# A change to a kernel

A Trainium2 kernel in Tile for eight cores. Each change is traced through the code before it is run; then its result is given, and at the end why.

## The inputs

From the reference program:

~~~python
D_MODEL = 1024
BATCH = 1
SEQ = 1024
DEPTH = 1
CHUNK = 64
Q_BLOCK = 128
A_HEADS = 8
A_HEAD_DIM = 64
A_WIDTH = A_HEADS * A_HEAD_DIM
KV_LATENT = 128
IDX_HEADS = 8
IDX_DIM = 64
TOPK_MAX = 256
B_HEADS = 8
B_HEAD_DIM = 64
B_WIDTH = B_HEADS * B_HEAD_DIM
W_LORA = 64
A_LORA = 64
G_LORA = 128
D_FF = 4 * D_MODEL
RMS_EPS = 1e-6
GN_EPS = 64e-5
N_IN_A = A_WIDTH + KV_LATENT + IDX_HEADS * IDX_DIM + IDX_DIM + IDX_HEADS
N_IN_B = 3 * B_WIDTH + W_LORA + A_LORA + G_LORA
N_IN = N_IN_A + N_IN_B
MIX_WIDTH = A_WIDTH + B_WIDTH
kernel_name = 'hybrid_dsa_rwkv7_adaln_block'
_first_inputs = setup_float32
~~~

The reference program's inputs, by name, type and shape, before any split over the cores:

~~~text
x: bfloat16 [1, 1024, 1024]
c: bfloat16 [1, 1024]
w_ada: bfloat16 [1, 1024, 6144]
b_ada: bfloat16 [1, 6144]
g_mix: bfloat16 [1, 1024]
g_ffn: bfloat16 [1, 1024]
w_in: bfloat16 [1, 1024, 3016]
g_q: bfloat16 [1, 64]
g_k: bfloat16 [1, 64]
g_kv: bfloat16 [1, 128]
w_uk: bfloat16 [1, 128, 8, 64]
w_uv: bfloat16 [1, 128, 8, 64]
mu_shift: bfloat16 [1, 1792]
w0: bfloat16 [1, 512]
w2: bfloat16 [1, 64, 512]
a0: bfloat16 [1, 512]
a2: bfloat16 [1, 64, 512]
g2: bfloat16 [1, 128, 512]
k_k: bfloat16 [1, 512]
k_a: bfloat16 [1, 512]
r_k: bfloat16 [1, 8, 64]
ln_w: bfloat16 [1, 512]
ln_b: bfloat16 [1, 512]
w_out: bfloat16 [1, 1024, 1024]
w_ff1: bfloat16 [1, 1024, 4096]
w_ff2: bfloat16 [1, 4096, 1024]
~~~

## The kernel

This version passes the check below. Parts that the changes do not touch are left out, as marked.

~~~python
import numpy as np
import ml_dtypes
import concourse.bass as bass
from concourse import mybir
BF = mybir.dt.bfloat16
F32 = mybir.dt.float32
ALU = mybir.AluOpType
ACTF = mybir.ActivationFunctionType
AX = mybir.AxisListType
CORES = ("core_a", "core_b", "hbm")
G8 = [list(range(8))]
NA = 1224
NIT1, NIT2 = 9, 10
DEC = float(np.exp(-0.5))
def input_shard_spec():
    c8 = CORES
    return {
        "x": (None, c8, None),
        "c": (None, c8),
        "w_ada": (None, c8, None),
        "w0": (None, c8),
        "a0": (None, c8),
# ... lines 23 to 30 left out
    }
def _consts():
    p = np.arange(128)
    ident = np.eye(128)
# ... lines 35 to 60 left out
class Arena:
    def __init__(self, pool, size):
        self.pool, self.live, self.size, self.peak = pool, [], size, 0
    def reserve(self, nbytes, lo=0):
        nbytes = (nbytes + 31) // 32 * 32
        at = lo
        for o, n in sorted(self.live):
            if at + nbytes <= o:
                break
            at = max(at, o + n)
        assert at + nbytes <= self.size, (at, nbytes, sorted(self.live))
        self.live.append((at, nbytes))
        self.peak = max(self.peak, at + nbytes)
        return at, nbytes
    def fits(self, nbytes):
        at = 0
        for o, n in sorted(self.live):
            if at + nbytes <= o:
                return True
            at = max(at, o + n)
        return at + nbytes <= self.size
    def t(self, shape, dt, name, bufs=1, group=None, lo=0):
        n = 1
        for d in shape[1:]:
            n *= d
        r = Ring(self, shape, dt, name, bufs, self.reserve(((n * (4 if dt == F32 else 2)) + 31) // 32 * 32 * bufs, lo))
        if group is not None:
            group.append(r)
        return r if bufs > 1 else r.new()
    def free(self, group):
        for r in group:
            self.live.remove(r.span)
        group.clear()
class Ring:
    def __init__(self, arena, shape, dt, name, bufs, span):
        self.a, self.shape, self.dt, self.name, self.bufs, self.span, self.k = arena, shape, dt, name, bufs, span, 0
    def new(self):
        self.k += 1
        return self.a.pool.tile(list(self.shape), self.dt, name="%s_%d" % (self.name, self.k), tag=self.name,
                                bufs=self.bufs, offset=self.span[0])
def kernel(tc, ins, outs):
    nc = tc.nc
    V, S, T, P, SY = nc.vector, nc.scalar, nc.tensor, nc.gpsimd, nc.sync
# ... lines 104 to 108 left out
    pid = SY.partition_id()
    def bc(ap, n, axis=None):
        sh = list(ap.shape)
        if axis is None:
            return ap.unsqueeze(len(sh)).broadcast_to(sh + [n])
        return ap.unsqueeze(axis).broadcast_to(sh[:axis] + [n] + sh[axis:])
    def dep(inst, on):
        tc.add_manual_dep(
            inst.ins, on.ins.name,
            mybir.DependencyInfo(mybir.DependencyClass.Sync, mybir.DependencyReason.DATA),
            reason="prefetch pacing",
        )
    from contextlib import ExitStack
    with ExitStack() as es:
# ... lines 123 to 125 left out
        def ps(name, dt=F32, tag="a"):
            return pps.tile([128, 512 if dt == F32 else 1024], dt, name=name, tag="ps" + tag, bufs={"a": 3, "b": 4, "l": 1}[tag])
        def psb(name, dt=F32):
            return ps(name, dt, "b")
        AK = []
        ident = ar.t([128, 128], BF, "ident")
# ... lines 132 to 167 left out
        S.dma_start(out=wada[:], in_=ins["w_ada"][0, :, 0:2048])
# ... lines 169 to 175 left out
        AM = cbt[:, 0:256].rearrange("p (a f) -> p a f", a=4)
        LM = cbt[:, 256:640].rearrange("p (l f) -> p l f", l=6)
        BLK = cbt[:, 640:768]
        SCAN = cbt[:, 768:1280]
        IDC = cbt[:, 1280:1344]
# ... lines 181 to 184 left out
        V.memset(nh[:], -0.5)
        def rsqp(o, tmp, i, scale, n):
            V.tensor_scalar(tmp, i, scale, 1e-6, ALU.mult, ALU.add)
            P.tensor_tensor(out=o, in0=tmp, in1=nh[:, 0:n], op=ALU.pow)
        def rsq(o, tmp, i, scale, eps):
            S.activation(tmp, i, ACTF.Ln, scale=scale, bias=cst[:, eps:eps + 1])
            S.activation(o, tmp, ACTF.Exp, scale=-0.5)
# ... lines 192 to 197 left out
        V.tensor_tensor(out=sil[:, 2:3], in0=cvec[:], in1=sil[:, 3:4], op=ALU.mult)
        V.tensor_copy(silh[:, 0:1], sil[:, 2:3])
        V.tensor_tensor(out=silh[:, 1:2], in0=sil[:, 2:3], in1=silh[:, 0:1], op=ALU.subtract)
        V.tensor_copy(identf[:], ident[:])
        vecs = ar.t([128, 64], F32, "vecs", group=H)
        def ada(lo, hi, nm, w, tag="a"):
            n = hi - lo
            pm = ps("pm" + nm, tag=tag)
# ... lines 206 to 251 left out
        V.tensor_tensor(out=xr[:], in0=pxT[:].rearrange("p (j t) -> p j t", j=8), in1=bc(rb[:], 8, 1), op=ALU.mult)
        s1 = ar.t([128, 8], F32, "s1", group=H)
        V.scalar_tensor_tensor(out=s1[:], in0=modf[:, 8:16], scalar=1.0, in1=gvec[:, 0:8], op0=ALU.add, op1=ALU.mult)
# ... lines 255 to 271 left out
        dep(SY.dma_start(out=lor[0:64, 0, :], in_=ins["w2"][0]), hhi_i)
        dep(SY.dma_start(out=lor[64:128, 0, :], in_=ins["a2"][0]), hhi_i)
        dep(SY.dma_start(out=lor[:, 1, :], in_=ins["g2"][0]), hhi_i)
        dep(SY.dma_start(out=wA[:, :, 640:1152], in_=w_in[:, :, 640:1152]), hhi_i)
        dep(SY.dma_start(out=gqk[:, 0, :], in_=ins["g_q"][0].partition_broadcast(128)), hhi_i)
        dep(SY.dma_start(out=gqk[:, 1, :], in_=ins["g_k"][0].partition_broadcast(128)), hhi_i)
        dep(SY.dma_start(out=cbt[:], in_=cb_d[:, :]), hhi_i)
        dep(SY.dma_start(out=wA[:, :, 0:512], in_=w_in[:, :, 0:512]), hhi_i)
        dep(SY.dma_start(out=lnb[:, 0, :], in_=ins["ln_w"][0].partition_broadcast(128)), hhi_i)
        dep(SY.dma_start(out=lnb[:, 1, :], in_=ins["ln_b"][0].partition_broadcast(128)), hhi_i)
        AT = []
# ... lines 283 to 291 left out
        with tc.manual_schedule(engines={mybir.EngineType.PE}):
# ... lines 293 to 299 left out
            k_ = b1t([128, 512], F32, "xk_")
            def rkv(i, X):
                pb_ = psb("prkv%d" % i)
                for hf in range(2):
                    for j in range(8):
                        T.matmul(pb_[64 * hf:64 * hf + 64, :].rearrange("p (r t) -> p r t", r=4), wB[:, j, 64 * i:64 * i + 64],
                                 hall[:, 4 * hf:4 * hf + 4, j, :], start=(j == 0), stop=(j == 7))
                raw = rawR.new()
                V.memset(raw[0:64, 0:1], 0.0)
                S.activation(raw[:, 1:513], pb_[:], ACTF.Copy, scale=par[:, i:i + 1])
                V.tensor_copy(raw[64:128, 0:1], raw[0:64, 512:513])
                V.scalar_tensor_tensor(out=X[:], in0=pb_[:], scalar=der[:, i:i + 1], in1=raw[:, 0:512], op0=ALU.mult, op1=ALU.add)
            def qproj(nm, col, tag="a"):
# ... lines 313 to 330 left out
                E = P if nm == "q" else V
# ... lines 332 to 337 left out
                return q2
            def qtrans(nm, q2, tag="a"):
                for z in range(2):
                    pt = ps("ptq", BF, tag)
                    for h in range(8):
                        T.transpose(pt[:, 128 * h:128 * h + 128], q2[:, z, h, :, :].rearrange("p a f -> p (a f)"), ident[:])
                    S.copy(stk[nm][:, z].rearrange("p h t -> p (h t)"), pt[:])
            def proj(p, lo, hi, n0=0):
                for z, hh in enumerate((hhi, hlo)):
                    for j in range(8):
                        T.matmul(p[:, 0:hi - lo], hh[:, j, :], wA[:, j, lo:hi], start=(j == 0 and z == 0), stop=(j == 7 and z == 1))
# ... lines 349 to 405 left out
            for z in range(2):
                T.transpose(pct[:, 128 * z:128 * z + 128], ck2[:, z, :], ident[:])
            ckT = ar.t([128, 256], BF, "ckT", group=H0)
            V.tensor_copy(ckT[:], pct[:, 0:256])
            pkf = ps("pkf")
            pvf = ps("pvf")
            for z in range(2):
                T.matmul(pkf[:], ckT[:, 128 * z:128 * z + 128], wuk[:], start=(z == 0), stop=(z == 1))
            for z in range(2):
                T.matmul(pvf[:], ckT[:, 128 * z:128 * z + 128], wuv[:], start=(z == 0), stop=(z == 1))
            vown = ar.t([128, 512], BF, "vown", group=H0)
            S.copy(vown[:], pvf[:])
            sq = ar.t([128, 8, 64], F32, "sq", group=H)
            S.activation(sq[:].rearrange("p h d -> p (h d)"), pkf[:], ACTF.Square)
# ... lines 420 to 422 left out
            kn = ar.t([128, 8, 64], F32, "kn", group=H0)
            V.tensor_tensor(out=kn[:], in0=pkf[:].rearrange("p (h d) -> p h d", h=8), in1=bc(rk_[:, 2, :], 64), op=ALU.mult)
            kn2 = ar.t([128, 8, 2, 64], BF, "kn2", group=H0)
            S.copy(kn2[:, :, 0, :], kn[:])
            V.tensor_tensor(out=kn2[:, :, 1, :], in0=kn[:], in1=kn2[:, :, 0, :], op=ALU.subtract)
            ppar = ps("ppar")
            dep(V.tensor_copy(prd[:, 0, :], prow[0:8, :]), ki_i)
            dep(V.tensor_copy(prd[:, 1, :], prow[0:8, :]), ki_i)
            T.matmul(ppar[:, 0:8], prd[:].rearrange("p a f -> p (a f)"), ident[0:8, 0:8], start=True, stop=True)
            V.tensor_copy(par[:, 0:8], ppar[:, 0:8])
            V.tensor_scalar(der[:, 0:3], par[:, 0:3], -1.0, 1.0, ALU.mult, ALU.add)
# ... lines 434 to 442 left out
            S.activation(sqk[:], k_[:], ACTF.Square, scale=par[:, 5:6])
            pss = psb("pss")
            T.matmul(pss[:], BLK, sqk[:], start=True, stop=True)
            inv = b1t([128, 512], F32, "inv")
            V.tensor_scalar(inv[:], pss[:], 1e-24, None, ALU.max)
# ... lines 448 to 450 left out
            V.scalar_tensor_tensor(out=kkn[:], in0=k_[:], scalar=par[:, 5:6], in1=inv[:], op0=ALU.mult, op1=ALU.mult)
            pkT = ps("pkT", BF)
            for h in range(8):
                T.transpose(pkT[:, 128 * h:128 * h + 128], kn2[:, h, :, :].rearrange("p a f -> p (a f)"), ident[:])
            kT = ar.t([128, 1024], BF, "kT", group=H0)
            kT_i = S.copy(kT[:], pkT[:])
            dep(SY.dma_start(out=wadab[:], in_=ins["w_ada"][0, :, 2048:6144]), kT_i)
            with tc.collective(replica_groups=G8, shared_outs=[kiall[:], kall[:], vall[:]], sems=3) as cc:
                r0, r1, r2 = cc.sems
# ... lines 460 to 468 left out
            rkv(2, v_)
            pw = psb("pw")
            pa = psb("pa")
            for hf in range(2):
                T.matmul(pw[64 * hf:64 * hf + 64, :].rearrange("p (r t) -> p r t", r=4), lor[0:64, 0, :], lall[0:64, 4 * hf:4 * hf + 4, 0, :], start=True, stop=True)
            for hf in range(2):
                T.matmul(pa[64 * hf:64 * hf + 64, :].rearrange("p (r t) -> p r t", r=4), lor[64:128, 0, :], lall[64:128, 4 * hf:4 * hf + 4, 0, :], start=True, stop=True)
            ld = b1t([128, 512], F32, "ld")
            t0 = S.activation(ld[:], pw[:], ACTF.Tanh, bias=der[:, 5:6], scale=0.5)
            dep(t0, ln_last)
            V.tensor_scalar(ld[:], ld[:], -0.5 * DEC, -0.5 * DEC, ALU.mult, ALU.add)
            tha = b1t([128, 512], F32, "tha")
# ... lines 481 to 490 left out
            E1p = b1t([128, 512], F32, "E1p")
            eC = bpt([128, 8], F32, "eC")
            S.activation(E2[:], dd[:], ACTF.Exp, scale=-1.0)
            S.activation(E1p[:], dp[:], ACTF.Exp)
            S.activation(E1[:], dd[:], ACTF.Exp)
            S.activation(eC[:], cs3[:, :, 63], ACTF.Exp)
            KR = bpt([128, 4, 2, 128], BF, "KR")
            kb = bpt([128, 512], BF, "kb")
            bb = bpt([128, 512], BF, "bb")
            rk2 = bpt([128, 512], BF, "rk2")
            t1 = b1t([128, 512], F32, "t1")
            t2 = b1t([128, 512], F32, "t2")
            v4 = lambda a: a.rearrange("p (b t) -> p b t", b=4)
            V.tensor_scalar(t1[:], tha[:], der[:, 8:9], der[:, 9:10], ALU.mult, ALU.add)
            V.tensor_tensor(out=t1[:], in0=t1[:], in1=k_[:], op=ALU.mult)
            V.tensor_scalar(t2[:], tha[:], 0.5, 0.5, ALU.mult, ALU.add)
            P.tensor_tensor(out=rk2[:], in0=t1[:], in1=r_[:], op=ALU.mult)
            V.tensor_tensor(out=t2[:], in0=t2[:], in1=kkn[:], op=ALU.mult)
            V.tensor_tensor(out=bb[:], in0=t2[:], in1=E2[:], op=ALU.mult)
            V.tensor_tensor(out=KR[:, :, 0, :], in0=v4(kkn[:]), in1=v4(E1p[:]), op=ALU.mult)
            V.tensor_tensor(out=KR[:, :, 1, :], in0=v4(r_[:]), in1=v4(E1[:]), op=ALU.mult)
            V.tensor_tensor(out=kb[:], in0=t1[:], in1=E2[:], op=ALU.mult)
            qtrans("i", qi2)
        last_proj = V.memset(cst[:, 5:6], 0.0)
        ar.free(BE)
        ar.free(B1)
        QS = (slice(0, 64), slice(64, 128))
        At = bpt([128, 8, 4, 64], BF, "At")
        AmL = bpt([128, 8, 6, 64], BF, "AmL")
        for hf in range(2):
            hs = QS[hf]
            for pr in range(2):
                pA = psb("pA")
                pAv = pA[:].rearrange("p (b a t) -> p b a t", b=2, a=4)
                for bl in range(2):
                    b = 2 * pr + bl
                    for c in range(2):
                        ts = slice(128 * b + 64 * c, 128 * b + 64 * c + 64)
                        rhs = KR[hs, b, :, 64 * c:64 * c + 64]
                        T.matmul(pAv[QS[c], bl, 0:2, :], bb[hs, ts], rhs, start=True, stop=True)
                        T.matmul(pAv[QS[c], bl, 2:4, :], kb[hs, ts], rhs, start=True, stop=True)
                bs2 = slice(4 * hf + 2 * pr, 4 * hf + 2 * pr + 2)
                V.tensor_tensor(out=At[:, bs2], in0=pAv, in1=bc(AM, 2, 1), op=ALU.mult)
                for blk in range(4 * hf + 2 * pr, 4 * hf + 2 * pr + 2):
                    V.tensor_tensor(out=AmL[:, blk], in0=bc(At[:, blk, 0, :], 6, 1), in1=LM, op=ALU.mult)
        P.iota(iot[:], pattern=[[1, 1024]], base=0, channel_multiplier=0, allow_small_or_imprecise_dtypes=True)
        dep(S.activation(dist[:], iot[:], ACTF.Abs, bias=tabt[:, 0:1]), kT_i)
        V.tensor_scalar(iot[:], iot[:], tabt[:, 1:2], 1e30, ALU.is_ge, ALU.mult)
        qT = stk["i"]
        V.scalar_tensor_tensor(out=wab[:, 0, :], in0=widx[:], scalar=-1.0, in1=widx[:], op0=ALU.mult, op1=ALU.max)
        V.tensor_scalar(wab[:, 1, :], widx[:], 0.0, 2.0, ALU.is_ge, ALU.mult)
        V.tensor_scalar(wab[:, 1, :], wab[:, 1, :], -1.0, None, ALU.add)
        for h in range(8):
            dep(V.tensor_scalar(dgs[:, h, :], ident[:], wab[:, 1, h:h + 1], None, ALU.mult), kT_i)
        bs_ = ar.t([128, 16], F32, "bs_", group=AT)
        stp = ar.t([128, 24], F32, "stp", group=AT)
        stm = ar.t([128, 24], F32, "stm", group=AT)
        for half in range(2):
            psc = ps("psc", tag="l")
            for h in range(8):
                pr_ = ps("prel")
                for z in range(2):
                    T.matmul(pr_[:].rearrange("p (r t) -> p r t", r=4), qT[:, z, h, :], kiall[:, 4 * half:4 * half + 4, :], start=(z == 0), stop=(z == 1))
                rl = rlbR.new()
                if h % 2:
                    V.tensor_scalar(rl[:], pr_[:], 0.0, wab[:, 0, h:h + 1], ALU.max, ALU.mult)
                else:
                    S.activation(rl[:], pr_[:], ACTF.Relu, scale=wab[:, 0, h:h + 1])
                T.matmul(psc[:], dgs[:, h, :], rl[:], start=(h == 0), stop=(h == 7))
            hs = slice(512 * half, 512 * half + 512)
            jk = relR.new()
            V.tensor_tensor_reduce(out=jk[:, 0:512], in0=psc[:], in1=iot[:, hs], scale=1.0, scalar=-3e38, op0=ALU.subtract, op1=ALU.max, accum_out=bs_[:, 8 + half:9 + half])
            V.tensor_tensor_reduce(out=sc[:, hs], in0=psc[:], in1=iot[:, hs], scale=1.0, scalar=3e38, op0=ALU.add, op1=ALU.min, accum_out=bs_[:, 10 + half:11 + half])
        V.tensor_tensor(out=bs_[:, 0:1], in0=bs_[:, 8:9], in1=bs_[:, 9:10], op=ALU.max)
        V.tensor_tensor(out=bs_[:, 1:2], in0=bs_[:, 10:11], in1=bs_[:, 11:12], op=ALU.min)
        V.tensor_tensor(out=bs_[:, 2:3], in0=bs_[:, 0:1], in1=bs_[:, 1:2], op=ALU.subtract)
        V.tensor_scalar(bs_[:, 7:8], bs_[:, 0:1], bs_[:, 1:2], -0.5, ALU.add, ALU.mult)
        V.tensor_scalar(stp[:], tabt[:, 10:34], bs_[:, 2:3], None, ALU.mult)
        V.tensor_scalar(stm[:], tabt[:, 34:58], bs_[:, 2:3], None, ALU.mult)
        tok = bpt([128, 4, 4, 2, 64], BF, "tok")
        for pi, pair in enumerate(((0, 1), (2, 3))):
            pt = psb("pt%d" % pi, BF)
            for z, wh in enumerate(pair):
                for b in range(4):
                    src = (KR[:, b, 0, :], kb[:, 128 * b:128 * b + 128], bb[:, 128 * b:128 * b + 128], v_[:, 128 * b:128 * b + 128])[wh]
                    T.transpose(pt[:, 512 * z + 128 * b:512 * z + 128 * b + 128], src, ident[:])
            if pi == 0:
                S.copy(tok[:, 0:2].rearrange("p w b h f -> p (w b h f)"), pt[:])
            else:
                S.activation(tok[:, 2].rearrange("p b h f -> p (b h f)"), pt[:, 0:512], ACTF.Copy, scale=-1.0)
                S.copy(tok[:, 3].rearrange("p b h f -> p (b h f)"), pt[:, 512:1024])
        qq2 = qproj("q", 0, "l")
        ada(16, 48, "b", wadab, "l")
        qtrans("q", qq2, "l")
        ar.free(H)
        pbR = ar.t([128, 1024], BF, "pb", bufs=2, group=AT)
        pTR = ar.t([128, 8, 128], BF, "pT", bufs=2, group=AT)
        den = ar.t([128, 5, 8], F32, "den", group=AT)
        gt1b = ar.t([128, 1024], F32, "gt1b")
# ... lines 590 to 592 left out
        V.tensor_tensor(out=modh[:, 1, :], in0=modf[:], in1=modh[:, 0, :], op=ALU.subtract)
        for gi, (dst, base) in enumerate(((gt1b, 16), (gt2b, 40))):
            for half in range(2):
                pgb = ps("pgb", tag="l")
                for j in range(4):
                    jj = base + 4 * half + j
                    for z in range(2):
                        T.matmul(pgb[:, 128 * j:128 * j + 128], modh[:, z, jj:jj + 1].broadcast_to([128, 128]), ident[:], start=(z == 0), stop=(z == 1))
                S.copy(dst[:, 512 * half:512 * half + 512], pgb[:])
        V.scalar_tensor_tensor(out=s2[:], in0=modf[:, 32:40], scalar=1.0, in1=gvec[:, 8:16], op0=ALU.add, op1=ALU.mult)
        cnt, tpn, inc = bs_[:, 3:4], bs_[:, 4:5], bs_[:, 5:6]
        tp = bs_[:, 6:7]
        it = 0
        for stage, nit in enumerate((NIT1, NIT2)):
            if stage == 0:
                V.memset(tp, 0.0)
            else:
                V.tensor_tensor(out=bs_[:, 7:8], in0=bs_[:, 7:8], in1=tp, op=ALU.subtract)
                V.memset(tp, 0.0)
            S.activation(d[:, 0:512], sc[:, 0:512], ACTF.Identity, bias=bs_[:, 7:8])
            V.tensor_scalar(d[:, 512:1024], sc[:, 512:1024], bs_[:, 7:8], None, ALU.add)
            for _ in range(nit):
                V.tensor_tensor(out=tpn, in0=tp, in1=stp[:, it:it + 1], op=ALU.add)
                V.tensor_scalar(cj[:], d[:], tp, 0.0, ALU.is_gt, ALU.add, accum_out=cnt)
                V.scalar_tensor_tensor(out=inc, in0=cnt, scalar=768.5, in1=stm[:, it:it + 1], op0=ALU.is_le, op1=ALU.mult)
                V.tensor_tensor(out=tp, in0=tpn, in1=inc, op=ALU.add)
                it += 1
        V.tensor_tensor(out=tp, in0=tp, in1=tabt[:, 58:59], op=ALU.max)
        wchunk = []
        w1d = ins["w_ff1"][0].rearrange("(j p) f -> p j f", p=128)
        w2d = ins["w_ff2"][0].rearrange("(k p) d -> p k d", p=128)
        wod = ins["w_out"][0].rearrange("(j p) d -> p j d", p=128)
        wchunk += [("o", i, wod[:, :, 512 * i:512 * i + 512], [128, 8, 512]) for i in range(2)]
        wchunk += [("1", i, w1d[:, :, 512 * i:512 * i + 512], [128, 8, 512]) for i in range(8)]
        wchunk += [("2", i, w2d[:, 8 * (i % 4):8 * (i % 4) + 8, 512 * (i // 4):512 * (i // 4) + 512], [128, 8, 512]) for i in range(8)]
        wt = {}
        WO, W1, W2 = [], [], []
        def load_w(n, after=None):
            for _ in range(n):
                kind, i, src, shape = wchunk[0]
                if not ar.fits(8192):
                    break
                wchunk.pop(0)
                t = ar.t(shape, BF, "w%s%d" % (kind, i), group={"o": WO, "1": W1, "2": W2}[kind])
                d = SY.dma_start(out=t[:], in_=src)
                if after is not None:
                    dep(d, after)
                wt[kind, i] = t
        load_w(2, last_proj)
        Yt = [None, None]
        PmR = bpt([128, 4, 64], BF, "Pm", bufs=3)
        XnR = bpt([128, 4, 64], BF, "Xn", bufs=4)
        YnR = bpt([128, 4, 64], BF, "Yn", bufs=5)
        XY = [None, None]
        f4 = lambda a: a.rearrange("p b t -> p (b t)")
        def mm4(po, lhs, rhs, eye=False):
            for b in range(4):
                for c in range(2):
                    o = po[QS[c], 64 * b:64 * b + 64]
                    if eye:
                        T.matmul(o, ident[QS[c], 64 * c:64 * c + 64], IDC[QS[c], :], start=True, stop=False)
                    T.matmul(o, lhs(b)[QS[c]], rhs(b)[QS[c]], start=not eye, stop=True)
        for g in range(2):
            pX = psb("pX")
            mm4(pX, lambda b: AmL[:, 4 * g + b, 0, :], lambda b: IDC, True)
            X = XnR.new()
            S.copy(f4(X[:]), pX[:, 0:256])
            Y = YnR.new()
            V.tensor_tensor(out=Y[:], in0=AmL[:, 4 * g:4 * g + 4, 0, :], in1=bc(IDC, 4, 1), op=ALU.add)
            XY[g] = (X, Y)
        for l in range(1, 6):
            Pms = [None, None]
            for g in range(2):
                pP = psb("pP")
                X = XY[g][0]
                mm4(pP, lambda b: AmL[:, 4 * g + b, l, :], lambda b: X[:, b, :], True)
                Pms[g] = PmR.new()
                S.copy(f4(Pms[g][:]), pP[:, 0:256])
            for g in range(2):
                X, Y = XY[g]
                Pm = Pms[g]
                if l < 5:
                    pX = psb("pX")
                    mm4(pX, lambda b: Y[:, b, :], lambda b: Pm[:, b, :])
                    X = XnR.new()
                    S.copy(f4(X[:]), pX[:, 0:256])
                pY = psb("pY")
                mm4(pY, lambda b: Pm[:, b, :], lambda b: Y[:, b, :])
                Yn = YnR.new()
                S.copy(f4(Yn[:]), pY[:, 0:256])
                XY[g] = (X, Yn)
                Yt[g] = Yn
        Zt = bpt([128, 8, 64], BF, "Zt")
        pZ = psb("pZ")
        for blk in range(8):
            hf, b = divmod(blk, 4)
            for c in QS:
                T.matmul(pZ[c, 64 * blk:64 * blk + 64], At[c, blk, 2, :], tok[c, 3, b, hf, :], start=True, stop=True)
        S.copy(Zt[:].rearrange("p b f -> p (b f)"), pZ[:])
        UW = bpt([128, 8, 2, 64], BF, "UW")
        for hf in range(2):
            pU = psb("pU")
            for b in range(4):
                blk = hf * 4 + b
                for c in QS:
                    T.matmul(pU[c, 128 * b:128 * b + 64], Yt[hf][c, b, :], Zt[c, blk, :], start=True, stop=True)
                    T.matmul(pU[c, 128 * b + 64:128 * b + 128], Yt[hf][c, b, :], tok[c, 0, b, hf, :], start=True, stop=True)
            S.copy(UW[:, 4 * hf:4 * hf + 4].rearrange("p b a f -> p (b a f)"), pU[:])
        bon = bpt([128, 8], F32, "bon")
        pbn = psb("pbn")
        for b in range(4):
            T.matmul(pbn[:, 2 * b:2 * b + 2], rk2[:, 128 * b:128 * b + 128], rkb[:], start=True, stop=True)
        V.tensor_copy(bon[:].rearrange("p (h b) -> p h b", h=2), pbn[:, 0:8].rearrange("p (b h) -> p h b", h=2))
        pg = psb("pg")
        for blk in range(8):
            T.matmul(pg[:, 64 * blk:64 * blk + 64], lall[:, blk, 1, :], lor[:, 1, :], start=True, stop=True)
        gsb = bpt([128, 8, 64], F32, "gsb")
        S.copy(gsb[:].rearrange("p b f -> p (b f)"), pg[:])
        bv = bpt([128, 8, 64], F32, "bv")
        glw = bpt([128, 8, 64], F32, "glw")
        for hf in range(2):
            P.tensor_tensor(out=bv[:, 4 * hf:4 * hf + 4, :], in0=tok[:, 3, :, hf, :], in1=bc(bon[:, 4 * hf:4 * hf + 4], 64), op=ALU.mult)
        P.tensor_tensor(out=bv[:], in0=bv[:], in1=bc(lnb[:, 1, :], 8, 1), op=ALU.add)
        P.tensor_tensor(out=bv[:], in0=bv[:], in1=gsb[:], op=ALU.mult)
        P.tensor_tensor(out=glw[:], in0=gsb[:], in1=bc(lnb[:, 0, :], 8, 1), op=ALU.mult)
        Msb = bpt([128, 4, 2, 64], BF, "Msb")
        eCv = eC[:].rearrange("p (b q) -> p b q", q=2)
        pQ = [psb("pQ0"), psb("pQ1")]
        for q in range(2):
            for hf in range(2):
                for b in range(4):
                    blk = hf * 4 + b
                    T.matmul(pQ[q][QS[hf], 64 * b:64 * b + 64], UW[QS[q], blk, 1, :], At[QS[q], blk, 1, :], start=True, stop=True)
        Qf = bpt([128, 4, 128], F32, "Qf")
        Qt = bpt([128, 4, 128], BF, "Qt")
        pMG = [psb("pMG0"), psb("pMG1")]
        pO = [psb("pO0"), psb("pO1")]
        for blk in range(8):
            hf, b = divmod(blk, 4)
            for c in QS:
                o = pO[hf][c, 64 * b:64 * b + 64]
                T.matmul(o, At[c, blk, 3, :], tok[c, 3, b, hf, :], start=(b == 0), stop=False)
                lastO = T.matmul(o, At[c, blk, 1, :], UW[c, blk, 0, :], start=False, stop=False)
        for q in (1, 0):
            qs = slice(64 * q, 64 * q + 64)
            for hf in range(2):
                hs = slice(64 * hf, 64 * hf + 64)
                for b in range(4):
                    blk = hf * 4 + b
                    m_ = T.matmul(pMG[q][hs, 64 * b:64 * b + 64], UW[qs, blk, 1, :], tok[qs, 2, b, hf, :], start=True, stop=True)
                    dep(m_, lastO)
                    o = pMG[q][hs, 256 + 64 * b:256 + 64 * b + 64]
                    T.matmul(o, tok[qs, 1, b, hf, :], tok[qs, 3, b, hf, :], start=True, stop=False)
                    T.matmul(o, tok[qs, 2, b, hf, :], UW[qs, blk, 0, :], start=False, stop=True)
        Gh = bpt([128, 8, 64], BF, "Gh")
        Ghv = Gh[:].rearrange("p (b q) f -> p b q f", q=2)
        for q in (1, 0):
            gv = pMG[q][:, 256:512].rearrange("p (b f) -> p b f", b=4)
            S.copy(Ghv[:, :, q, :], gv)
            V.tensor_tensor(out=Msb[:, :, q, :], in0=pMG[q][:, 0:256].rearrange("p (b f) -> p b f", b=4), in1=bc(eCv[:, :, q], 64), op=ALU.mult)
        for q in range(2):
            V.tensor_tensor(out=Qf[:, :, 64 * q:64 * q + 64], in0=pQ[q][:, 0:256].rearrange("p (b t) -> p b t", b=4), in1=KR[:, :, 1, 64 * q:64 * q + 64], op=ALU.add)
        P.tensor_tensor(out=Qt[:].rearrange("p b (q f) -> p (b q) f", q=2), in0=Qf[:].rearrange("p b (q f) -> p (b q) f", q=2), in1=bc(eC[:], 64), op=ALU.mult)
        pS = [psb("pS0"), psb("pS1")]
        Zf = bpt([128, 16, 64], F32, "Zf")
        Zb = bpt([128, 16, 64], BF, "Zb")
        yb = bpt([128, 8, 64], BF, "yb")
        V.tensor_copy(Zb[0:64, 1, :], pMG[0][0:64, 256:320])
        V.tensor_copy(Zf[0:64, 1, :], pMG[0][0:64, 256:320])
        lt = S.preload_act_table_set("natural_log_exp_and_others")
        dep(lt, last_tanh)
        def group_norm(hf):
            bs = slice(4 * hf, 4 * hf + 4)
            Of = bpt([128, 4, 64], F32, "Of%d" % hf)
            gs = bpt([128, 4, 4], F32, "gs%d" % hf)
            pOv = pO[hf][:, 0:256].rearrange("p (b f) -> p b f", b=4)
            V.tensor_reduce(out=gs[:, 0, :], in_=pOv, axis=AX.X, op=ALU.add)
            V.tensor_scalar(gs[:, 1, :], gs[:, 0, :], 1.0 / 64, None, ALU.mult)
            V.tensor_tensor(out=Of[:], in0=pOv, in1=bc(gs[:, 1, :], 64), op=ALU.subtract)
            osq = bpt([128, 4, 64], F32, "osq%d" % hf)
            S.activation(osq[:].rearrange("p b f -> p (b f)"), Of[:].rearrange("p b f -> p (b f)"), ACTF.Square)
            V.tensor_reduce(out=gs[:, 2, :], in_=osq[:], axis=AX.X, op=ALU.add)
            E = V if hf else P
            E.tensor_tensor(out=Of[:], in0=Of[:], in1=glw[:, bs, :], op=ALU.mult)
            dep(S.activation(gs[:, 1, :], gs[:, 2, :], ACTF.Ln, scale=1.0 / 64, bias=cst[:, 2:3]), lt)
            S.activation(gs[:, 3, :], gs[:, 1, :], ACTF.Exp, scale=-0.5)
            E.tensor_tensor(out=Of[:], in0=Of[:], in1=bc(gs[:, 3, :], 64), op=ALU.mult)
            E.tensor_tensor(out=yb[:, bs, :], in0=Of[:], in1=bv[:, bs, :], op=ALU.add)
        for n in range(1, 16):
            hf, ci = divmod(n, 8)
            hs = slice(64 * hf, 64 * hf + 64)
            b, q = divmod(ci, 2)
            qs = slice(64 * q, 64 * q + 64)
            if n < 15:
                o = pS[n % 2][hs, 0:64]
                T.matmul(o, ident[hs, 64 * hf:64 * hf + 64], Gh[hs, ci, :], start=True, stop=False)
                T.matmul(o, Msb[hs, b, q, :], Zb[hs, n, :], start=False, stop=True)
                if ci < 7:
                    V.scalar_tensor_tensor(out=Zb[hs, n + 1, :], in0=Zf[hs, n, :], scalar=eC[hs, ci:ci + 1], in1=o, op0=ALU.mult, op1=ALU.add)
                V.scalar_tensor_tensor(out=Zf[hs, n + 1, :], in0=Zf[hs, n, :], scalar=eC[hs, ci:ci + 1], in1=o, op0=ALU.mult, op1=ALU.add)
                if ci == 7:
                    V.tensor_copy(Zb[64:128, n + 1, :], Zf[0:64, n + 1, :])
                    V.tensor_copy(Zf[64:128, n + 1, :], Zf[0:64, n + 1, :])
            T.matmul(pO[hf][qs, 64 * b:64 * b + 64], Qt[hs, b, 64 * q:64 * q + 64], Zb[hs, n, :], start=False, stop=(ci >= 6))
            if n == 15:
                group_norm(0)
        group_norm(1)
        with tc.collective(replica_groups=G8, shared_outs=[mixB[:]], sems=1) as cc:
            (recv,) = cc.sems
            inc = cc.remote_dma_broadcast_einops(mixB[:], yb[:], remote_sem=recv, rearrange="R p S f -> S p R f")
            cc.wait_inc(recv, inc, acquire=[mixB[:]])
        ar.free(BK)
        load_w(9)
        for half in range(2):
            hs = slice(512 * half, 512 * half + 512)
            V.tensor_scalar(iot[:, hs], d[:, hs], tp, -1e30, ALU.is_gt, ALU.mult)
            V.tensor_tensor(out=dist[:, hs], in0=iot[:, hs], in1=dist[:, hs], op=ALU.subtract)
        qT = stk["q"]
        po = ps("po", tag="l")
        def logits(h):
            lg = relR.new()
            for half in range(2):
                pl = ps("plg")
                hs = slice(512 * half, 512 * half + 512)
                for z in range(2):
                    T.matmul(pl[:].rearrange("p (r t) -> p r t", r=4), qT[:, z, h, :], kall[:, 4 * half:4 * half + 4, 128 * h:128 * h + 128], start=(z == 0), stop=(z == 1))
                V.tensor_tensor_reduce(out=lg[:, hs], in0=pl[:], in1=dist[:, hs], scale=float(2.0 ** -(h + 1)), scalar=-3e38,
                                       op0=ALU.add, op1=ALU.max, accum_out=den[:, half, h:h + 1])
            V.tensor_scalar(den[:, 2, h:h + 1], den[:, 0, h:h + 1], den[:, 1, h:h + 1], -1.0, ALU.max, ALU.mult)
            pb = pbR.new()
            S.activation(pb[:], lg[:], ACTF.Exp, bias=den[:, 2, h:h + 1], accum_out=den[:, 3, h:h + 1])
            return pb
        nxt = logits(0)
        for h in range(8):
            pb = nxt
            if h < 7:
                nxt = logits(h + 1)
            pt = psb("ppT", BF)
            pt2 = psb("ppT2", BF) if h == 7 else pt
            for b in range(8):
                T.transpose((pt2 if b >= 4 else pt)[:, 128 * b:128 * b + 128], pb[:, 128 * b:128 * b + 128], ident[:])
            pT = pTR.new()
            pTf = pT[:].rearrange("p b t -> p (b t)")
            if h == 7:
                S.copy(pTf[:, 0:512], pt[:, 0:512])
                V.tensor_copy(pTf[:, 512:1024], pt2[:, 512:1024])
                pmx = ps("pmx", BF)
                for e in range(4):
                    T.transpose(pmx[:, 128 * e:128 * e + 128], mixB[:, 2 * e:2 * e + 2, :].rearrange("p h d -> p (h d)"), ident[:])
                V.tensor_copy(mixT[:, 4:8].rearrange("p e t -> p (e t)"), pmx[:, 0:512])
                for half in range(2):
                    for e in (4, 5, 6, 7, 0, 1, 2):
                        T.matmul(px[half][:], mixT[:, e, :], wt["o", half][:, e, :], start=(e == 4), stop=False)
            elif h % 2:
                S.copy(pTf, pt[:])
            else:
                V.tensor_copy(pTf, pt[:])
            for b in range(8):
                T.matmul(po[:, 64 * h:64 * h + 64], pT[:, b, :], vall[:, b, 64 * h:64 * h + 64], start=(b == 0), stop=(b == 7))
            if h == 6:
                px = [psb("px0"), psb("px1")]
            if h >= 6:
                pr = slice(0, 6) if h == 6 else slice(6, 8)
                e0, ne = (0, 3) if h == 6 else (3, 1)
                V.reciprocal(den[:, 4, pr], den[:, 3, pr])
                V.tensor_tensor(out=oA[:, pr, :], in0=po[:, 128 * e0:128 * (e0 + ne)].rearrange("p (h d) -> p h d", h=2 * ne), in1=bc(den[:, 4, pr], 64), op=ALU.mult)
                pmx = ps("pmx", BF)
                for e in range(ne):
                    T.transpose(pmx[:, 128 * e:128 * e + 128], oA[:, 2 * (e0 + e):2 * (e0 + e) + 2, :].rearrange("p h d -> p (h d)"), ident[:])
                V.tensor_copy(mixT[:, e0:e0 + ne].rearrange("p e t -> p (e t)"), pmx[:, 0:128 * ne])
        ar.free(AT)
# ... lines 864 to 869 left out
        for half in range(2):
            T.matmul(px[half][:], mixT[:, 3, :], wt["o", half][:, 3, :], start=False, stop=True)
        for half in range(2):
            hs = slice(512 * half, 512 * half + 512)
            V.tensor_tensor(out=x2[:, hs], in0=px[half][:], in1=gt1b[:, hs], op=ALU.mult)
            V.tensor_tensor(out=x2[:, hs], in0=x2[:, hs], in1=x_t[:, hs], op=ALU.add)
            S.activation(xn[:, hs], x2[:, hs], ACTF.Square, accum_out=fs[:, half:half + 1])
        V.tensor_tensor(out=fs[:, 2:3], in0=fs[:, 0:1], in1=fs[:, 1:2], op=ALU.add)
        rsq(fs[:, 4:5], fs[:, 3:4], fs[:, 2:3], 1.0 / 1024, 1)
        for half in range(2):
            hs = slice(512 * half, 512 * half + 512)
            V.tensor_scalar(xn[:, hs], x2[:, hs], fs[:, 4:5], None, ALU.mult)
        h2 = ar.t([128, 8, 128], BF, "h2")
        urR = ar.t([128, 512], BF, "ur", bufs=2)
        ar.free(WO)
        load_w(len(wchunk))
        assert not wchunk
        ob = ar.t([128, 1024], BF, "ob")
        ph2 = [ps("ph2a", BF), psb("ph2b", BF)]
        for j in range(8):
            T.transpose(ph2[j % 2][:, 128 * (j // 2):128 * (j // 2) + 128], xn[:, 128 * j:128 * j + 128], ident[:])
        for j in range(8):
            src = ph2[j % 2][:, 128 * (j // 2):128 * (j // 2) + 128]
            if j % 2:
                S.activation(h2[:, j, :], src, ACTF.Identity, bias=modf[:, 24 + j:25 + j], scale=s2[:, j:j + 1])
            else:
                V.tensor_scalar(h2[:, j, :], src, s2[:, j:j + 1], modf[:, 24 + j:25 + j], ALU.mult, ALU.add)
        for g in range(8):
            pu = ps("pu", tag="ab"[g % 2])
            for f in range(4):
                for j in range(8):
                    T.matmul(pu[:, 128 * f:128 * f + 128], wt["1", g][:, j, 128 * f:128 * f + 128], h2[:, j, :], start=(j == 0), stop=(j == 7))
            ur = urR.new()
            S.activation(ur[:], pu[:], ACTF.Relu)
            V.scalar_tensor_tensor(out=u2[:, 4 * g:4 * g + 4, :].rearrange("p f t -> p (f t)"), in0=pu[:], scalar=0.0, in1=ur[:], op0=ALU.max, op1=ALU.mult)
        ar.free(W1)
        oall = ar.t([128, 2, 8, 512], BF, "oall")
        for half in range(2):
            hs = slice(512 * half, 512 * half + 512)
            pf = ps("pf%d" % half, tag="ab"[half])
            for k in range(32):
                T.matmul(pf[:], u2[:, k, :], wt["2", 4 * half + k // 8][:, k % 8, :], start=(k == 0), stop=(k == 31))
# ... lines 912 to 920 left out
~~~

## The check

Each version is built for the chip and then run in the instruction-level simulator with its race detector on. The run must end, and the outputs must be finite and agree with the reference within bounds. A version can fail by a data race, a semaphore race, a deadlock, NaN or inf, wrong values, a read of memory that it has not written, or a refusal by the build. The simulator fills memory that was never written with NaN and refuses most reads of bytes that still belong to an earlier tile. Tile gives a tile its slot at its first write; tiles of one tag take their slots in the order in which the code first writes them, while other ready work may be reordered; a deadlock over slots is found when the kernel is built.

## Change 1, to the kernel above

~~~diff
--- before.py
+++ after.py
@@ -533,6 +533,49 @@
                 V.tensor_tensor(out=At[:, bs2], in0=pAv, in1=bc(AM, 2, 1), op=ALU.mult)
                 for blk in range(4 * hf + 2 * pr, 4 * hf + 2 * pr + 2):
                     V.tensor_tensor(out=AmL[:, blk], in0=bc(At[:, blk, 0, :], 6, 1), in1=LM, op=ALU.mult)
+        Yt = [None, None]
+        PmR = bpt([128, 4, 64], BF, "Pm", bufs=3)
+        XnR = bpt([128, 4, 64], BF, "Xn", bufs=4)
+        YnR = bpt([128, 4, 64], BF, "Yn", bufs=5)
+        XY = [None, None]
+        f4 = lambda a: a.rearrange("p b t -> p (b t)")
+        def mm4(po, lhs, rhs, eye=False):
+            for b in range(4):
+                for c in range(2):
+                    o = po[QS[c], 64 * b:64 * b + 64]
+                    if eye:
+                        T.matmul(o, ident[QS[c], 64 * c:64 * c + 64], IDC[QS[c], :], start=True, stop=False)
+                    T.matmul(o, lhs(b)[QS[c]], rhs(b)[QS[c]], start=not eye, stop=True)
+        for g in range(2):
+            pX = psb("pX")
+            mm4(pX, lambda b: AmL[:, 4 * g + b, 0, :], lambda b: IDC, True)
+            X = XnR.new()
+            S.copy(f4(X[:]), pX[:, 0:256])
+            Y = YnR.new()
+            V.tensor_tensor(out=Y[:], in0=AmL[:, 4 * g:4 * g + 4, 0, :], in1=bc(IDC, 4, 1), op=ALU.add)
+            XY[g] = (X, Y)
+        for l in range(1, 6):
+            Pms = [None, None]
+            for g in range(2):
+                pP = psb("pP")
+                X = XY[g][0]
+                mm4(pP, lambda b: AmL[:, 4 * g + b, l, :], lambda b: X[:, b, :], True)
+                Pms[g] = PmR.new()
+                S.copy(f4(Pms[g][:]), pP[:, 0:256])
+            for g in range(2):
+                X, Y = XY[g]
+                Pm = Pms[g]
+                if l < 5:
+                    pX = psb("pX")
+                    mm4(pX, lambda b: Y[:, b, :], lambda b: Pm[:, b, :])
+                    X = XnR.new()
+                    S.copy(f4(X[:]), pX[:, 0:256])
+                pY = psb("pY")
+                mm4(pY, lambda b: Pm[:, b, :], lambda b: Y[:, b, :])
+                Yn = YnR.new()
+                S.copy(f4(Yn[:]), pY[:, 0:256])
+                XY[g] = (X, Yn)
+                Yt[g] = Yn
         P.iota(iot[:], pattern=[[1, 1024]], base=0, channel_multiplier=0, allow_small_or_imprecise_dtypes=True)
         dep(S.activation(dist[:], iot[:], ACTF.Abs, bias=tabt[:, 0:1]), kT_i)
         V.tensor_scalar(iot[:], iot[:], tabt[:, 1:2], 1e30, ALU.is_ge, ALU.mult)
@@ -639,49 +682,6 @@
                     dep(d, after)
                 wt[kind, i] = t
         load_w(2, last_proj)
-        Yt = [None, None]
-        PmR = bpt([128, 4, 64], BF, "Pm", bufs=3)
-        XnR = bpt([128, 4, 64], BF, "Xn", bufs=4)
-        YnR = bpt([128, 4, 64], BF, "Yn", bufs=5)
-        XY = [None, None]
-        f4 = lambda a: a.rearrange("p b t -> p (b t)")
-        def mm4(po, lhs, rhs, eye=False):
-            for b in range(4):
-                for c in range(2):
-                    o = po[QS[c], 64 * b:64 * b + 64]
-                    if eye:
-                        T.matmul(o, ident[QS[c], 64 * c:64 * c + 64], IDC[QS[c], :], start=True, stop=False)
-                    T.matmul(o, lhs(b)[QS[c]], rhs(b)[QS[c]], start=not eye, stop=True)
-        for g in range(2):
-            pX = psb("pX")
-            mm4(pX, lambda b: AmL[:, 4 * g + b, 0, :], lambda b: IDC, True)
-            X = XnR.new()
-            S.copy(f4(X[:]), pX[:, 0:256])
-            Y = YnR.new()
-            V.tensor_tensor(out=Y[:], in0=AmL[:, 4 * g:4 * g + 4, 0, :], in1=bc(IDC, 4, 1), op=ALU.add)
-            XY[g] = (X, Y)
-        for l in range(1, 6):
-            Pms = [None, None]
-            for g in range(2):
-                pP = psb("pP")
-                X = XY[g][0]
-                mm4(pP, lambda b: AmL[:, 4 * g + b, l, :], lambda b: X[:, b, :], True)
-                Pms[g] = PmR.new()
-                S.copy(f4(Pms[g][:]), pP[:, 0:256])
-            for g in range(2):
-                X, Y = XY[g]
-                Pm = Pms[g]
-                if l < 5:
-                    pX = psb("pX")
-                    mm4(pX, lambda b: Y[:, b, :], lambda b: Pm[:, b, :])
-                    X = XnR.new()
-                    S.copy(f4(X[:]), pX[:, 0:256])
-                pY = psb("pY")
-                mm4(pY, lambda b: Pm[:, b, :], lambda b: Y[:, b, :])
-                Yn = YnR.new()
-                S.copy(f4(Yn[:]), pY[:, 0:256])
-                XY[g] = (X, Yn)
-                Yt[g] = Yn
         Zt = bpt([128, 8, 64], BF, "Zt")
         pZ = psb("pZ")
         for blk in range(8):
@@ -744,8 +744,9 @@
                     o = pMG[q][hs, 256 + 64 * b:256 + 64 * b + 64]
                     T.matmul(o, tok[qs, 1, b, hf, :], tok[qs, 3, b, hf, :], start=True, stop=False)
                     T.matmul(o, tok[qs, 2, b, hf, :], UW[qs, blk, 0, :], start=False, stop=True)
-        Gh = bpt([128, 8, 64], BF, "Gh")
-        Ghv = Gh[:].rearrange("p (b q) f -> p b q f", q=2)
+        Gh = bpt([128, 8, 2, 64], BF, "Gh")
+        P.memset(Gh[:, :, 1, :], 0.0)
+        Ghv = Gh[:, :, 0, :].rearrange("p (b q) f -> p b q f", q=2)
         for q in (1, 0):
             gv = pMG[q][:, 256:512].rearrange("p (b f) -> p b f", b=4)
             S.copy(Ghv[:, :, q, :], gv)
@@ -754,11 +755,16 @@
             V.tensor_tensor(out=Qf[:, :, 64 * q:64 * q + 64], in0=pQ[q][:, 0:256].rearrange("p (b t) -> p b t", b=4), in1=KR[:, :, 1, 64 * q:64 * q + 64], op=ALU.add)
         P.tensor_tensor(out=Qt[:].rearrange("p b (q f) -> p (b q) f", q=2), in0=Qf[:].rearrange("p b (q f) -> p (b q) f", q=2), in1=bc(eC[:], 64), op=ALU.mult)
         pS = [psb("pS0"), psb("pS1")]
-        Zf = bpt([128, 16, 64], F32, "Zf")
-        Zb = bpt([128, 16, 64], BF, "Zb")
+        Zf = bpt([128, 2, 128], F32, "Zf")
+        Zb = bpt([128, 8, 128], BF, "Zb")
+        Ze = bpt([64, 64], BF, "Ze")
+        Rb = bpt([64, 8, 64], BF, "Rb")
         yb = bpt([128, 8, 64], BF, "yb")
-        V.tensor_copy(Zb[0:64, 1, :], pMG[0][0:64, 256:320])
-        V.tensor_copy(Zf[0:64, 1, :], pMG[0][0:64, 256:320])
+        P.memset(Zb[:, 0, 0:64], 0.0)
+        P.memset(Zf[:, 0, 0:64], 0.0)
+        V.tensor_copy(Zb[:, 0, 64:128], IDC)
+        V.tensor_copy(Zf[:, 0, 64:128], IDC)
+        pR = ps("pR", tag="l")
         lt = S.preload_act_table_set("natural_log_exp_and_others")
         dep(lt, last_tanh)
         def group_norm(hf):
@@ -778,24 +784,31 @@
             S.activation(gs[:, 3, :], gs[:, 1, :], ACTF.Exp, scale=-0.5)
             E.tensor_tensor(out=Of[:], in0=Of[:], in1=bc(gs[:, 3, :], 64), op=ALU.mult)
             E.tensor_tensor(out=yb[:, bs, :], in0=Of[:], in1=bv[:, bs, :], op=ALU.add)
-        for n in range(1, 16):
-            hf, ci = divmod(n, 8)
-            hs = slice(64 * hf, 64 * hf + 64)
+        for ci in range(8):
             b, q = divmod(ci, 2)
-            qs = slice(64 * q, 64 * q + 64)
-            if n < 15:
-                o = pS[n % 2][hs, 0:64]
-                T.matmul(o, ident[hs, 64 * hf:64 * hf + 64], Gh[hs, ci, :], start=True, stop=False)
-                T.matmul(o, Msb[hs, b, q, :], Zb[hs, n, :], start=False, stop=True)
-                if ci < 7:
-                    V.scalar_tensor_tensor(out=Zb[hs, n + 1, :], in0=Zf[hs, n, :], scalar=eC[hs, ci:ci + 1], in1=o, op0=ALU.mult, op1=ALU.add)
-                V.scalar_tensor_tensor(out=Zf[hs, n + 1, :], in0=Zf[hs, n, :], scalar=eC[hs, ci:ci + 1], in1=o, op0=ALU.mult, op1=ALU.add)
-                if ci == 7:
-                    V.tensor_copy(Zb[64:128, n + 1, :], Zf[0:64, n + 1, :])
-                    V.tensor_copy(Zf[64:128, n + 1, :], Zf[0:64, n + 1, :])
-            T.matmul(pO[hf][qs, 64 * b:64 * b + 64], Qt[hs, b, 64 * q:64 * q + 64], Zb[hs, n, :], start=False, stop=(ci >= 6))
-            if n == 15:
-                group_norm(0)
+            qs = QS[q]
+            o = pS[ci % 2]
+            for hf in range(2 if ci < 7 else 1):
+                hs = QS[hf]
+                T.matmul(o[hs, 0:128], ident[hs, 64 * hf:64 * hf + 64], Gh[hs, ci], start=True, stop=False)
+                T.matmul(o[hs, 0:128], Msb[hs, b, q, :], Zb[hs, ci, :], start=False, stop=True)
+            if ci < 7:
+                V.scalar_tensor_tensor(out=Zb[:, ci + 1, :], in0=Zf[:, ci % 2, :], scalar=eC[:, ci:ci + 1], in1=o[:, 0:128], op0=ALU.mult, op1=ALU.add)
+                V.scalar_tensor_tensor(out=Zf[:, (ci + 1) % 2, :], in0=Zf[:, ci % 2, :], scalar=eC[:, ci:ci + 1], in1=o[:, 0:128], op0=ALU.mult, op1=ALU.add)
+            else:
+                V.scalar_tensor_tensor(out=Ze[:], in0=Zf[0:64, ci % 2, 0:64], scalar=eC[0:64, ci:ci + 1], in1=o[0:64, 0:64], op0=ALU.mult, op1=ALU.add)
+            T.matmul(pR[0:64, 64 * ci:64 * ci + 64], Zb[64:128, ci, 64:128], Qt[64:128, b, 64 * q:64 * q + 64], start=True, stop=True)
+            if ci:
+                for hf in range(2):
+                    T.matmul(pO[hf][qs, 64 * b:64 * b + 64], Qt[QS[hf], b, 64 * q:64 * q + 64], Zb[QS[hf], ci, 0:64], start=False, stop=(hf == 0 and ci >= 6))
+            if ci == 5:
+                S.copy(Rb[:, 0:6].rearrange("p n t -> p (n t)"), pR[0:64, 0:384])
+            if ci == 7:
+                S.copy(Rb[:, 6:8].rearrange("p n t -> p (n t)"), pR[0:64, 384:512])
+        for ci in range(8):
+            b, q = divmod(ci, 2)
+            T.matmul(pO[1][QS[q], 64 * b:64 * b + 64], Rb[:, ci, :], Ze[:], start=False, stop=(ci >= 6))
+        group_norm(0)
         group_norm(1)
         with tc.collective(replica_groups=G8, shared_outs=[mixB[:]], sems=1) as cc:
             (recv,) = cc.sems
~~~

### Trace

1. Hunks in order.
   - Hunk 1: the six-level inverse block (`PmR`, `XnR`, `YnR`, `mm4`, both loops) moves up to just after `AmL`. It uses PSUM tag "psb" (4 slots) and rings of 3, 4 and 5 × 512 B.
   - Hunk 2: the old copy of that block goes.
   - Hunk 3: `Gh` becomes [128, 8, 2, 64], with half 1 zeroed by `P.memset`.
   - Hunk 4: `Zf` becomes [128, 2, 128] and `Zb` [128, 8, 128]. `Ze` and `Rb` are new, as is `pR` in tag "psl" (1 slot). Chunk 0 is seeded by memsets and `IDC`.
   - Hunk 5: the 15-step chain becomes 8 steps over both halves, then a correction loop adds `Rb`·`Ze` into `pO[1]`.

2. Hunk 1, inputs. Are the inputs written by the new place? `AmL` is written in the loop just above for all 8 blocks; `ident`, `IDC` and `QS` exist. No name of the block is used between the old place and the new one except locals that are reassigned. `Yt` is read only later, by `pU`.

3. Hunk 1, ring slots. Each level makes 2 `Pm`, 2 `Xn` (for l < 5) and 2 `Yn`. At l=1 `Pm` takes slots 0 and 1, and at l=2 slots 2 and 0; slot 0's old readers are the l=1 products, already issued. `Yn` holds 2 live old plus 2 new within 5. The counts are those of the old place. "psb" tiles are first written here after the four `pA`, and each is emptied by one copy before more are needed, so nothing cyclic appears.

4. Hunk 1, space. The rings need 1536 + 2048 + 2560 = 6144 B earlier, while `H` is still live. `BE` and `B1` are freed just before, and `b1t` holds many 2 KiB tiles. The total cannot be formed, since the allocations of several groups are left out. Later sizes change by −3072 (`Zf`), +1024 (`Gh`), +128 (`Ze`) and +1024 (`Rb`), a net saving.

5. Hunk 3. The copies fill `Gh[:, :, 0, :]` and the memset fills half 1, so all bytes are written before `Gh[hs, ci]` is read. That operand has free shape [2, 64] against an output of 128 columns. The element counts match and both are contiguous; whether the builder demands equal ranks is not shown by the printed lines.

6. Hunk 5, first trip, ci=0. `o = pS[0]`. For hf=0, rows 0–63 write partitions 0–63; for hf=1, rows 64–127 write 64–127. The start flags clear separate quadrants. The DVE forms `Zb[:, 1]` from `Zf` slot 0 and writes `Zf` slot 1. Columns 0:64 give G0; columns 64:128 give the transition matrix, since `Gh` half 1 is zero. `pR[0:64, 0:64]` is Zb-transition^T · Qt, from rows 64–127. The `pO` products are skipped, which is right for a zero state.

7. Middle trip, ci=5, and last, ci=7. At 5, `Zf` slot 1 is read and slot 0 written, and `pR` columns 0:384 are copied to `Rb[:, 0:6]`. The write by ci=6 into the same bank is serialized against that copy by the tile framework. At 7, `Zf` slot 7 % 2 = 1 was written at ci=6, and `Zb[:, 7]` too. Only hf=0 runs, and `Ze` reads `o[0:64, 0:64]`, which it wrote. `Rb[:, 6:8]` is copied from 384:512. Every read has a writer.

8. Is the algebra right? With Z = Φ·Ze + Zlocal, Qt^T·Z = (Φ^T Qt)^T·Ze + Qt^T·Zlocal. `Rb[:, ci]` is Φ^T Qt laid out [i, t], so lhsT `Rb` and rhs `Ze` give [t, f] in `pO[1]`. The ci=0 term has Φ = I. Signs and indices agree; rounding Φ and R to BF16 adds modest error.

9. Tag "psl": `pR` follows `pgb` and precedes `po`. Its last reader is the copy at ci=7, which does not depend on `po`. No cycle closes. The removed pMG copies only release `pMG[0]` sooner for `pS`.

10. Do the accumulations into `pO` keep their bits? Start was set only at b=0; everything later has `start=False`, and the columns were written by the `At` products. The stop flags move to the correction loop for hf=1. Nothing clears the bits in between.

11. Which row tiles write each bank × quadrant? In `pQ`, `pMG`, `pS`, `pZ` and `pU` each quadrant of a bank sees a single row group. `pO` is the exception: the `At[c]` products use rows c, then `Qt[hs]` uses rows hs. In the passing code that switch is separated: `dep(m_, lastO)` is a Sync edge before `pMG`, and every `Zb` comes from `pMG`.

12. The new code switches again. At ci=7, `pO[1][QS[1], 192:256]` is written from rows 64–127 (`Qt[QS[1]]`). The correction at ci=1 writes `pO[1][QS[1], 0:64]` from rows 0–63 (`Rb`, `Ze`), and at ci=7 the very same columns. The Trainium skill's PSUM page says different row tiles may not access one bank at the same time and that software must synchronize them; the collision is an error or silently wrong sums.

13. Does some wait close this? The correction waits for `Ze`, whose semaphore comes from the `Msb` product of ci=7. In code order that product stands before the `pR`, `pO[0]` and `pO[1]` products of ci=7. The wait for `Rb[:, 6:8]` covers `pR` at ci=7, again before the `pO[1]` product. So for QS[0] the last row-64 product (ci=6) is covered through `Ze`. For QS[1] the ci=7 product is covered by no completion wait, only by TensorE queue order. The framework gives two TensorE instructions queue order only, which is enough except across row tiles. No `dep` stands here as it does for `lastO`. In time, the DVE trip for `Ze` probably outlasts the product, so a detector that looks only at actual overlap might stay quiet.

14. Weighing. The data flow, the initialized bytes, the slots and the algebra hold. The one product left unordered is the ci=7 product into `pO[1][64:128]`, against the corrections into that quadrant from the other row group. A race detector working from orderings is expected to report it as a PSUM conflict. The rank mismatch of `Gh[hs, ci]` and the earlier 6144 B are lesser risks. The forecast is a race, with a sizeable chance of a pass because of the `Ze` delay.

Verdict before the run: it fails with a data race (chance of passing: 44 in 100).

### Result

The version failed with a data race.

~~~text
concourse.bass_interp.WorkerRaceCondition: Worker process crashed during simulation: 1 (exit code 1), 2 (exit code 1), 3 (exit code 1), 4 (exit code 1), 5 (exit code 1), 6 (exit code 1), 7 (exit code 1), 8 (exit code 1)
Worker 1 raised bass_rust.PsumBankConflict: PSUM bank conflict (core 0): PE WRITE(pO1_1576) and the earlier PE WRITE(pO1_1576) both use PSUM bank 3, partitions 64-95, and nothing orders them: the earlier instruction is PE instruction #1899 and engine PE is only synchronized with PE instructions through #1893. PSUM collision: two Tensor Engine matmuls from different row tiles (stationary operands at SBUF partitions 64 and 0, tiling mode 64x64) write the same PSUM bank quadrant (partitions 64-127 and 64-127) without ordering. The PE array runs different row tiles of one tiling mode concurrently; [cut]
Prior Instruction I-1746 :  PE Matmult out=[dt.float32@pO1_1576_set+32960:[[512, 64], [1, 64]]] in=[dt.bfloat16@Zb_1_1669_set+66432:[[1024, 64], [1, 64]], dt.bfloat16@Qt_1_1572_set+33216:[[512, 64], [1, 64]]] start_tensor_calc=False stop_tensor_calc=False tile_size=(64, 64) tile_position=(64, 64) ldweights=False  update:S[PE_88]++1 layer=timed_kernel
Current Instruction I-1749 :  PE Matmult out=[dt.float32@pO1_1576_set+32768:[[512, 64], [1, 64]]] in=[dt.bfloat16@Ze_1_1670_set:[[64, 64], [1, 64]], dt.bfloat16@Rb_1_1671_set+64:[[512, 64], [1, 64]]] start_tensor_calc=False stop_tensor_calc=False tile_size=(64, 64) tile_position=(0, 64) ldweights=False  layer=timed_kernel
Prior Instruction Traceback:
File "kernel.py", line 803, in kernel
T.matmul(pO[hf][qs, 64 * b:64 * b + 64], Qt[QS[hf], b, 64 * q:64 * q + 64], Zb[QS[hf], ci, 0:64], start=False, stop=(hf == 0 and ci >= 6))
~~~

## Trying a fix

Steps 12 and 13 found it: I-1746 is the `Qt` product at ci=7 (+192 columns, row tile 64, instruction #1899), I-1749 the ci=1 correction (`Rb`+64, row tile 0). PE is synchronized only through #1893, so the corrections need a completion wait. The message is cut.

~~~diff
--- before.py
+++ after.py
@@ -801,5 +801,5 @@
             if ci:
                 for hf in range(2):
-                    T.matmul(pO[hf][qs, 64 * b:64 * b + 64], Qt[QS[hf], b, 64 * q:64 * q + 64], Zb[QS[hf], ci, 0:64], start=False, stop=(hf == 0 and ci >= 6))
+                    lastQ = T.matmul(pO[hf][qs, 64 * b:64 * b + 64], Qt[QS[hf], b, 64 * q:64 * q + 64], Zb[QS[hf], ci, 0:64], start=False, stop=(hf == 0 and ci >= 6))
             if ci == 5:
                 S.copy(Rb[:, 0:6].rearrange("p n t -> p (n t)"), pR[0:64, 0:384])
@@ -808,5 +808,5 @@
         for ci in range(8):
             b, q = divmod(ci, 2)
-            T.matmul(pO[1][QS[q], 64 * b:64 * b + 64], Rb[:, ci, :], Ze[:], start=False, stop=(ci >= 6))
+            dep(T.matmul(pO[1][QS[q], 64 * b:64 * b + 64], Rb[:, ci, :], Ze[:], start=False, stop=(ci >= 6)), lastQ)
         group_norm(0)
         group_norm(1)
~~~

After the loop `lastQ` names the ci=7 product into `pO[1]`, the last one from rows 64-127. A Sync edge to all eight corrections makes TensorE wait for its completion, as `dep(m_, lastO)` already does, whichever correction is issued first. The edge points backwards in code, so no cycle arises, and it takes no space. What remains is a fault hidden behind the first: BF16 rounding of `Rb` and `Ze`, or a later slot conflict. Both look unlikely. Chance of passing: 87 in 100.

The patched version failed with a data race.

~~~text
concourse.bass_interp.WorkerRaceCondition: Worker process crashed during simulation: 1 (exit code 1), 2 (exit code 1), 3 (exit code 1), 4 (exit code 1), 5 (exit code 1), 6 (exit code 1), 7 (exit code 1), 8 (exit code 1)
Worker 1 raised bass_rust.PsumBankConflict: PSUM bank conflict (core 0): PE WRITE(pO1_1576) and the earlier PE WRITE(pO1_1576) both use PSUM bank 3, partitions 64-95, and nothing orders them: the earlier instruction is PE instruction #1899 and engine PE is only synchronized with PE instructions through #1893. PSUM collision: two Tensor Engine matmuls from different row tiles (stationary operands at SBUF partitions 64 and 0, tiling mode 64x64) write the same PSUM bank quadrant (partitions 64-127 and 64-127) without ordering. The PE array runs different row tiles of one tiling mode concurrently; [cut]
[cut]
~~~

### A second try, on top of the first

The same message returns, #1899 against #1893, so the first try named the right pair but its patch fell short. A Sync edge from one TensorE instruction to another evidently gives queue order and no completion wait. `dep(m_, lastO)` works because `pMG` is then read by other engines, and the next `Msb` and `Zb` products wait for those. PE is known through #1893 because the corrections wait for `Ze`, and DVE formed `Ze` after the ci=7 `Msb` product; the `pR`, `pO[0]` and `pO[1]` products follow. The wait can pass through another engine. `Ze` is the place, since all eight corrections read it: form it after `lastQ` is issued and make that DVE instruction depend on `lastQ`. The edges on the corrections then add nothing and go.

~~~diff
--- before.py
+++ after.py
@@ -796,6 +796,4 @@
                 V.scalar_tensor_tensor(out=Zb[:, ci + 1, :], in0=Zf[:, ci % 2, :], scalar=eC[:, ci:ci + 1], in1=o[:, 0:128], op0=ALU.mult, op1=ALU.add)
                 V.scalar_tensor_tensor(out=Zf[:, (ci + 1) % 2, :], in0=Zf[:, ci % 2, :], scalar=eC[:, ci:ci + 1], in1=o[:, 0:128], op0=ALU.mult, op1=ALU.add)
-            else:
-                V.scalar_tensor_tensor(out=Ze[:], in0=Zf[0:64, ci % 2, 0:64], scalar=eC[0:64, ci:ci + 1], in1=o[0:64, 0:64], op0=ALU.mult, op1=ALU.add)
             T.matmul(pR[0:64, 64 * ci:64 * ci + 64], Zb[64:128, ci, 64:128], Qt[64:128, b, 64 * q:64 * q + 64], start=True, stop=True)
             if ci:
@@ -805,8 +803,9 @@
                 S.copy(Rb[:, 0:6].rearrange("p n t -> p (n t)"), pR[0:64, 0:384])
             if ci == 7:
+                dep(V.scalar_tensor_tensor(out=Ze[:], in0=Zf[0:64, ci % 2, 0:64], scalar=eC[0:64, ci:ci + 1], in1=o[0:64, 0:64], op0=ALU.mult, op1=ALU.add), lastQ)
                 S.copy(Rb[:, 6:8].rearrange("p n t -> p (n t)"), pR[0:64, 384:512])
         for ci in range(8):
             b, q = divmod(ci, 2)
-            dep(T.matmul(pO[1][QS[q], 64 * b:64 * b + 64], Rb[:, ci, :], Ze[:], start=False, stop=(ci >= 6)), lastQ)
+            T.matmul(pO[1][QS[q], 64 * b:64 * b + 64], Rb[:, ci, :], Ze[:], start=False, stop=(ci >= 6))
         group_norm(0)
         group_norm(1)
~~~

The edge now joins two engines, so DVE waits for the completion of #1899, and every correction waits for `Ze`. That covers both quadrants of `pO[1]`, because matmuls complete in order. `lastQ` needs `Zb[:, 7]` and `Qt`, never `Ze`, so no cycle closes, and no space or slot changes. The remaining risk is what the race hid: BF16 rounding of `Rb` and `Ze` against the bounds, or a fault later in the code. Chance of passing: 88 in 100.

The patched version passed the check.

The run confirms that a completion wait routed through DVE orders the corrections after `lastQ`, where the TensorE-to-TensorE edge alone did not; the patched version was not run on a chip. The patch cures the fault. It gives up one overlap: `Ze` can no longer be formed while the ci=7 `Qt` products run. The first try's "makes TensorE wait for its completion, as `dep(m_, lastO)` already does" is false: neither edge gives a completion wait by itself, and the one to the corrections left the products unsynchronized.

## Why change 1 failed

The Trainium skill's PSUM page gives the deciding rule: different row tiles may not access one PSUM bank at the same time, and software must order them.

In the passing kernel, `pO[1]` products after the `lastO` edge all use rows 64-127.

On a chip, overlapping writes of this 64-column width would raise a collision, but the delay through `Ze` may keep them apart: not run.

The trace in hindsight. The forecast was right. Steps 11, 12 and 13 decided it. The result settles step 13's doubt that the detector "might stay quiet": it reports missing order. Step 13 notes that no `dep` stands there as for `lastO`; the first try showed that such an edge between two TensorE instructions is not enough by itself. The run got past the build and reached this instruction, so the rank doubt of step 5 and the 6144 B space doubt of step 4, which rested on left-out allocations, did not fail first; the patched version keeps those parts unchanged and passed.

To carry over. When a change adds or moves matmuls that write a PSUM bank quadrant which other matmuls also write, accumulating or not, compare the start partitions of their operands; where the row tiles differ in one tiling mode, find a completion wait that covers the last earlier write, or a matmul issued after it, or an explicit drain between them. A wait for a matmul issued before it does not serve, and in this Tile kernel a dependency edge between two TensorE instructions did not serve either, while a wait through another engine did.
